# A change to a kernel

A Trainium2 kernel in Tile. Each change is traced through the code before it is run; then its result is given, and at the end why.

## The inputs

From the reference program:

~~~python
D_MODEL = 1024
BATCH = 1
SEQ = 512
DEPTH = 1
GDN_HEADS = 8
GDN_DK = 128
GDN_DV = 128
GDN_CONV = 4
GDN_CHUNK = 64
FOX_HEADS = 8
FOX_DH = 128
FOX_BLOCK = 128
D_FF = 4 * D_MODEL
EPS = 1e-6
GDN_QK_W = GDN_HEADS * GDN_DK
GDN_V_W = GDN_HEADS * GDN_DV
FOX_W = FOX_HEADS * FOX_DH
IN_SPLITS = (GDN_QK_W, GDN_QK_W, GDN_V_W, GDN_V_W, GDN_HEADS, GDN_HEADS,
             FOX_W, FOX_W, FOX_W, FOX_HEADS, D_MODEL, D_MODEL)
N_IN = sum(IN_SPLITS)
kernel_name = "hybrid_gdn_fox_gated_merge_block"
_drawn_inputs = setup_inputs
def setup_inputs(seed: int = 0) -> dict:
    key = jax.random.key(seed)
    ks = jax.random.split(key, 20)
    f32 = jnp.float32
    def nrm(k, shape, fan_in):
        return jax.random.normal(k, shape, f32) * (fan_in ** -0.5)
    def gain(k, shape):
        return 1.0 + 0.02 * jax.random.normal(k, shape, f32)
    dt = jnp.exp(jax.random.uniform(ks[5], (DEPTH, GDN_HEADS), f32,
                                    minval=float(np.log(1e-3)), maxval=float(np.log(1e-1))))
    return {
        "x": jax.random.normal(ks[0], (BATCH, SEQ, D_MODEL), f32),
        "norm_mix_g": gain(ks[1], (DEPTH, D_MODEL)),
        "w_in": nrm(ks[2], (DEPTH, D_MODEL, N_IN), D_MODEL),
        "gdn_conv_w": nrm(ks[3], (DEPTH, GDN_CONV, 2 * GDN_QK_W + GDN_V_W), GDN_CONV),
        "gdn_a_log": jnp.log(jax.random.uniform(ks[4], (DEPTH, GDN_HEADS), f32, minval=1.0, maxval=16.0)),
        "gdn_dt_bias": dt + jnp.log(-jnp.expm1(-dt)),
        "gdn_norm_g": gain(ks[6], (DEPTH, GDN_DV)),
        "fox_q_norm_g": gain(ks[7], (DEPTH, FOX_DH)),
        "fox_k_norm_g": gain(ks[8], (DEPTH, FOX_DH)),
        "fox_f_bias": jax.random.uniform(ks[9], (DEPTH, FOX_HEADS), f32, minval=2.0, maxval=6.0),
        "w_proj_gdn": nrm(ks[10], (DEPTH, GDN_V_W, D_MODEL), GDN_V_W),
        "w_proj_fox": nrm(ks[11], (DEPTH, FOX_W, D_MODEL), FOX_W),
        "w_out": nrm(ks[12], (DEPTH, D_MODEL, D_MODEL), D_MODEL),
        "norm_mlp_g": gain(ks[13], (DEPTH, D_MODEL)),
        "w_up": nrm(ks[14], (DEPTH, D_MODEL, D_FF), D_MODEL),
        "w_down": nrm(ks[15], (DEPTH, D_FF, D_MODEL), D_FF),
    }
def setup_inputs(seed=0):
    import zlib
    import numpy as np
    out = dict(_drawn_inputs(seed))
    spreads = {}
    factors = {'norm_mix_g': 4.378,
     'gdn_norm_g': 8.0,
     'fox_q_norm_g': 8.0,
     'fox_k_norm_g': 8.0,
     'norm_mlp_g': 12.158}
    for name, (base, spread) in spreads.items():
        noise = np.random.default_rng([zlib.crc32(name.encode()), seed]).standard_normal(out[name].shape)
        drawn = base * np.exp(spread * noise) if base else spread * noise
        out[name] = __import__('jax').numpy.asarray(drawn.astype(out[name].dtype))
    for name, factor in factors.items():
        out[name] = (out[name] * factor).astype(out[name].dtype)
    return out
~~~

## The kernel

This version passes the check below. Parts that the changes do not touch are left out, as marked.

~~~python
from contextlib import ExitStack
import concourse.bass as bass
import concourse.tile as tile
from concourse import mybir
from concourse.masks import (make_causal_mask, make_identity,
                             make_lower_triangular, make_upper_triangular)
F32 = mybir.dt.float32
F32R = mybir.dt.float32r
AF = mybir.ActivationFunctionType
ALU = mybir.AluOpType
AX = mybir.AxisListType
PSUM = bass.MemoryType.PSUM
DRAM = bass.MemoryType.DRAM
P = 128
T = 512
D = 1024
KT = D // P
# ... lines 18 to 24 stand in the diff
LA_RAW_MLP = 5
PER_UNIT = 2
PIN = (400, 400, 0)
# ... lines 28 to 33 stand in the diff
LA_RAW = 3
LA_SPLIT = 2
INV_STEP = 2500
def hybrid_block(tc, a, out):
    nc = tc.nc
    ctx = ExitStack()
    cp = ctx.enter_context(tc.tile_pool(name="cp", bufs=1))
    pgp = ctx.enter_context(tc.tile_pool(name="pgp", bufs=NPG))
    wraw = ctx.enter_context(tc.tile_pool(name="wraw", bufs=3))
    whl = ctx.enter_context(tc.tile_pool(name="whl", bufs=4))
    smp = ctx.enter_context(tc.tile_pool(name="smp", bufs=8))
    drp = ctx.enter_context(tc.tile_pool(name="drp", bufs=1, space=DRAM))
    mix = ExitStack()
    cm = mix.enter_context(tc.tile_pool(name="cm", bufs=1))
    rwp = mix.enter_context(tc.tile_pool(name="rwp", bufs=3))
# ... lines 49 to 54 stand in the diff
    n_names = [0]
    def nm(s):
        n_names[0] += 1
        return f"{s}_{n_names[0]}"
    TAGS = {"junk": 2, "proj": 4}
    TAGS_OF = {"relu": "proj", "z": "proj", "sg": "proj", "sq": "junk"}
    FOX_TAGS = ("bias", "p", "pTs")
    def page(dt=F32, s="pg"):
        if s in FOX_TAGS:
            return fxp.tile([P, T], dt, tag=s, name=nm(s))
        tag = TAGS_OF.get(s, s)
        if tag in TAGS:
            return pgp.tile([P, T], dt, tag=tag, name=nm(s), bufs=TAGS[tag])
        return pgp.tile([P, T], dt, tag="pg", name=nm(s))
    KEEP = ("ones", "ident", "c_norm_mlp_g", "ss_h", "r2_h")
    def const(shape, s, dt=F32):
# ... lines 71 to 78 stand in the diff
        return ap.rearrange("p (a b) -> p a b", a=n)
    def bc(ap, n):
        return ap.unsqueeze(2).to_broadcast(list(ap.shape) + [n])
    def cs(c):
        return slice(c * P, (c + 1) * P)
    mm = nc.tensor.matmul
    vec, act, pool = nc.vector, nc.scalar, nc.gpsimd
    def transposes(src, s):
        pt = atps(s)
        for c in range(NCH):
            nc.tensor.transpose(pt[:, cs(c)], src[:, cs(c)], ident)
        return pt
    tasks = []
    def tick():
        for t in list(tasks):
            try:
                next(t)
            except StopIteration:
                tasks.remove(t)
    def finish(*which):
        while any(t in tasks for t in which):
            tick()
    def start(gen):
# ... lines 102 to 114 stand in the diff
    MLP += [(w, 0, p, s_) for w, ps in (("w_o", ORDER[2:]), ("w_u", ORDER[:2])) for p in ps for s_ in range(NSUB)]
    for c in range(NC):
        more = c + 1 < NC
        MLP += [(w, c_, p, s_) for w, c_, p in (
            ("w_u", c, "P5"), ("w_d", c - 1 if more else -1, "P4"), ("w_u", c, "P3"), ("w_u", c, "P6"), ("w_u", c, "P7"),
            ("w_u", c, "P4"), ("w_d", c, "P1"), ("w_d", -1 if more else c - 1, "P4"), ("w_d", c, "P2"), ("w_d", c, "P5"),
            ("w_u", c + 1, "P1"), ("w_d", c, "P3" if more else "P6"), ("w_d", c, "P6" if more else "P3"),
            ("w_u", c + 1, "P2"), ("w_d", c, "P7")) for s_ in range(NSUB) if 0 <= c_ < NC]
    MLP += [("w_d", NC - 1, "P4", s_) for s_ in range(NSUB)]
    FACTOR = {"P1": (0, None), "P2": (3, None), "P5": (1, "P1"), "P6": (2, "P5"), "P3": (2, None), "P7": (1, "P3"),
              "P4": (3, "P6")}
    seq += [(p, (w, c, s_)) for w, c, p, s_ in MLP]
    raws, units = {}, []
    pos = [0]
    factors = {}
    fresh = []
    def load(n):
        nme, i = seq[n]
        if nme in FACTOR:
# ... lines 134 to 140 stand in the diff
                assert seq.index((old, i)) < len(units)
                nc.gpsimd.dma_start(raw, a[w][c, q, s_], accum_op=ALU.add)
            factors[nme, i] = raw
            raws[n] = raw, [slice(0, D)]
            return
        w = 256 if nme == "w_ab" else D
        raw = wraw.tile([P, D], F32, tag="raw", name=nm("raw"))
        cuts = [slice(0, 512), slice(512, D)] if 0 < n < 3 else [slice(0, w)]
        for c in cuts:
            nc.sync.dma_start(raw[:, c], a[nme][i][:, c])
        raws[n] = raw, cuts
    def prefetch_raw(n):
        for m in range(pos[0], min(len(seq), n)):
            if m not in raws:
# ... lines 155 to 161 stand in the diff
            raw, cuts = raws[len(units)]
            hi = whl.tile([P, D], F32R, tag="hi", name=nm("hi"))
            if not units:
                h3 = v3(hi[:, 0:512], KT)
                r3 = v3(raw[:, 0:256], KT)
                act.copy(h3[:, :, 0:32], r3)
                vec.tensor_tensor(h3[:, :, 32:64], r3, h3[:, :, 0:32].bitcast(F32), op=ALU.subtract)
                units.append((hi, None))
                continue
            lo = whl.tile([P, D], F32R, tag="lo", name=nm("lo"))
            for c in cuts:
                act.copy(hi[:, c], raw[:, c])
                vec.tensor_tensor(lo[:, c], raw[:, c], hi[:, c].bitcast(F32), op=ALU.subtract)
            units.append((hi, lo))
    def unit(nme):
# ... lines 177 to 185 stand in the diff
        ps = mmps()
        o = ps[:cols, :]
        for k in range(KT):
            w = hi[:, k * cols:(k + 1) * cols]
            mm(o, w, rhi(k), start=(k == 0), stop=False)
            mm(o, w, rlo(k), start=False, stop=False)
        tick()
        for k in range(KT):
            mm(o, lo[:, k * cols:(k + 1) * cols], rhi(k), start=False, stop=(k == KT - 1))
        return ps
    def split(src, scale=None, dst=None):
        hi, lo = dst or (page(F32R, "hi")[:, :], page(F32R, "lo")[:, :])
        if scale is None:
            act.copy(hi, src)
            vec.tensor_tensor(lo, src, hi.bitcast(F32), op=ALU.subtract)
        else:
            act.activation(hi, src, AF.Copy, scale=scale)
            vec.scalar_tensor_tensor(lo, src, scale, hi.bitcast(F32),
                                     op0=ALU.mult, op1=ALU.subtract)
        return hi, lo
# ... lines 206 to 213 left out
    pw = atps("warm")
    for _ in range(NWARM):
        mm(pw[:, 0:P], ones, ones, start=True, stop=True)
    def small_in(name, shape, eng=None):
# ... lines 218 to 224 left out
    mix_g = small_in("norm_mix_g", [P, KT], nc.gpsimd)
    xt = [page(s="x") for _ in range(KT)]
# ... lines 227 to 275 left out
    def uh(k):
        return uhi[k][:, :]
    def ul(k):
        return ulo[k][:, :]
# ... lines 280 to 286 left out
    for k in range(KT):
# ... lines 288 to 292 left out
        if k:
            vec.tensor_tensor(sqs, sqs, sq, op=ALU.add)
    first = [unit("w_ab"), unit("w_z"), unit("w_z")]
    fps = [mmps() for _ in first]
    for k in range(KT):
        w = first[0][0][:, k * 64:(k + 1) * 64]
        mm(fps[0][:64, :], w, xh(k), start=(k == 0), stop=False)
        mm(fps[0][:64, :], w, xl(k), start=False, stop=(k == KT - 1))
        for (hi, lo), o in zip(first[1:], fps[1:]):
            mm(o, hi[:, cs(k)], xh(k), start=(k == 0), stop=False)
            mm(o, hi[:, cs(k)], xl(k), start=False, stop=False)
            mm(o, lo[:, cs(k)], xh(k), start=False, stop=(k == KT - 1))
    pss = sumsq(sqs)
    def normalise():
# ... lines 307 to 314 stand in the diff
    glo = const([P, NCH, 8], "glo")
    kds = const([P, NCH, H], "kds")
    dec = const([P, NCH, H], "dec")
    nbe = const([P, NCH, H], "nbe")
    cc = const([P, NCH, H], "cc")
    rowd = drp.tile([3, NCH, H, P], F32, tag="rowd", name="rowd")
    def rowc(t):
        return t[:, :].unsqueeze(1).to_broadcast([P, NCH, H])
    def gates(ps):
        abT = page(s="abT")
        act.copy(abT[:64, :], ps[:64, :])
# ... lines 326 to 344 left out
        vec.tensor_scalar(beta, beta, 1.0, None, op0=ALU.add)
        vec.reciprocal(beta, beta)
        zz = const([P, NCH, 16], "zz")
        vec.tensor_scalar(zz, ee, 2.0, None, op0=ALU.add)
        vec.reciprocal(zz, zz)
        vec.tensor_tensor(zz, zz, ee, op=ALU.mult)
        vec.tensor_tensor(ee, zz, zz, op=ALU.mult)
# ... lines 352 to 355 left out
        vec.scalar_tensor_tensor(pp, pp, 1.0, zz, op0=ALU.add, op1=ALU.mult)
        vec.tensor_scalar(yy, yy, 0.0, None, op0=ALU.max)
        vec.scalar_tensor_tensor(gf, pp, 2.0, yy, op0=ALU.mult, op1=ALU.add)
# ... lines 359 to 390 left out
    def row_tile(src, v=None):
        t = rwp.tile([P, T], F32, tag="row", name=nm("row"))
        nc.sync.dma_start(v3(t[:, :], NCH) if v else t, src)
        return t
    def row_page(kind, h):
        return row_tile(rowd[kind, :, h, :].partition_broadcast(P), True)
    G = 4
# ... lines 398 to 402 left out
    def uppers(shape=(P, NCH, P)):
        return upper[:, :].unsqueeze(1).to_broadcast(list(shape))
    def decays(g, box, after=None):
        while after is not None and after in tasks:
# ... lines 407 to 412 left out
                pds[h] = atps("D")
# ... lines 414 to 434 left out
        ps = dense("w_gdn", uh, ul)
        cw = convw[:, h * 3 + j, :]
        y = page(s="conv")
        act.activation(y, ps, AF.Copy, scale=cw[:, 3:4])
# ... lines 439 to 448 left out
    def head(h, AT, q, k, v, box, res):
# ... lines 450 to 453 left out
        vec.tensor_scalar(ss, ss, EPS, None, op0=ALU.add)
        rsq(r, ss)
        vec.tensor_tensor(r2, r, r, op=ALU.mult)
        vec.tensor_tensor(kd, r2, kds[:, :, h], op=ALU.mult)
        vec.tensor_tensor(bv, ss, r, op=ALU.mult)
        vec.tensor_tensor(bv, bv, beta[:, :, h], op=ALU.mult)
        kn = page(s="kn")
# ... lines 461 to 465 left out
        pv = transposes(v, "vtm")
        vb = page(s="vb")
# ... lines 468 to 472 left out
        hi_ = h % G
        pkk = atps("kk")
        for c in range(NCH):
            mm(pkk[:, cs(c)], k[:, cs(c)], k[:, cs(c)], start=True, stop=True)
        for c in range(NCH):
            vec.scalar_tensor_tensor(AT[:, hi_ * NCH + c, :], pkk[:, cs(c)], r2[:, c:c + 1], eb[:, cs(c)],
# ... lines 479 to 482 left out
        for c in range(NCH):
            mm(pkq[:, cs(c)], k[:, cs(c)], q[:, cs(c)], start=True, stop=True)
        am = page(s="am")
        for c in range(NCH):
# ... lines 487 to 493 stand in the diff
        bl = [slice(b * B, (b + 1) * B) for b in range(4)]
        dg = page(s="dg")
        for b in range(4):
            act.copy(v3(dg[bl[b], :], NI), AT[bl[b], :, bl[b]])
        yield
        E_ = sbp.tile([P, B * B], F32, tag="sub", name=nm("E"))
# ... lines 500 to 504 left out
        E3 = v3(E_[:, :], B)
        X3 = v3(X_[:, :], B)
# ... lines 507 to 530 left out
        qs = page(s="Q")
# ... lines 532 to 551 left out
        for j0 in range(0, NI, 8):
            pq = atps("Q6")
            for i in range(8):
                mm(pq[64:128, i * 64:(i + 1) * 64], AT[0:64, j0 + i, 64:128], X2[0:64, j0 + i, :],
# ... lines 556 to 560 left out
            for i in range(8):
                mm(pq[0:64, i * 64:(i + 1) * 64], q6[64:128, i * 64:(i + 1) * 64], AT[64:128, j0 + i, 64:128],
                   start=True, stop=True)
            act.mul(AT[0:64, j0:j0 + 8, 64:128], v3(pq[0:64, :], 8), -1.0)
        yield
# ... lines 566 to 593 stand in the diff
                else:
                    for i in range(G):
                        vec.scalar_tensor_tensor(sn[:, cs(i)], st[:, cs(i)], dec[:, c, g * G + i:g * G + i + 1],
                                                 pS[:, cs(i)], op0=ALU.mult, op1=ALU.add)
# ... lines 598 to 605 stand in the diff
            act.activation(junk, om, AF.Square)
            if c < NCH - 1:
                st = sn
            yield
            so = small(12, "sso")
            vec.tensor_reduce(so[:, 0:4], v3(junk[:, :], G), axis=AX.X, op=ALU.add)
            vec.tensor_scalar(so[:, 4:8], ssqa[:, c, g * G:(g + 1) * G], EPS, EPS * P * P, op0=ALU.add, op1=ALU.mult)
            vec.tensor_tensor(so[:, 0:4], so[:, 0:4], so[:, 4:8], op=ALU.add)
            vec.tensor_scalar(so[:, 0:4], so[:, 0:4], 1.0 / P, None, op0=ALU.mult)
            rsq(so[:, 8:12], so[:, 0:4])
            pool.tensor_tensor(v3(om[:, :], G), v3(om[:, :], G), bc(so[:, 8:12], P), op=ALU.mult)
            nc.sync.dma_start(omd[g * G:(g + 1) * G, :, s].rearrange("h p e -> p h e"), v3(om[:, :], G))
    def group_chain(g, AT, hd, heads):
        while any(t in tasks for t in heads):
            yield
        yield from invert(AT)
# ... lines 622 to 628 stand in the diff
            ys = []
            for j in range(3):
                ys.append(project(h, j))
                tick()
            hts.append(start(head(h, AT, *ys, box, hd)))
# ... lines 634 to 650 stand in the diff
                act.activation(junk, qk[half], AF.Square)
                vec.tensor_reduce(sq[:, 4 * half:4 * half + 4], v3(junk[:, :], 4), axis=AX.X, op=ALU.add)
            vec.tensor_scalar(sq[:, 0:8], sq[:, 0:8], 1.0 / P, EPS, op0=ALU.mult, op1=ALU.add)
            rsq(sq[:, 8:16], sq[:, 0:8])
            for half in range(2):
                t = v3(qk[half][:, :], 4)
# ... lines 657 to 662 left out
            for tb in range(NCH):
                t = qk[tb // 2]
# ... lines 665 to 674 left out
            po = None
            st = {}
            for step in range(NCH + 2):
# ... lines 678 to 696 left out
                if 0 <= i < NCH:
                    n = (i + 1) * P
                    pt, sm = st[i]
# ... lines 700 to 702 left out
                    for c in range(i + 1):
                        nc.tensor.transpose(pT[:, cs(c)], pt[:, cs(c)], ident)
                    pTs = page(s="pTs")
                    act.copy(pTs[:, :n], pT[:, :n])
                    st[i] = pTs
                i = step - 2
                if 0 <= i < NCH:
# ... lines 710 to 716 stand in the diff
            nc.sync.dma_start(obd[h], o)
    def fox_pair(hp):
        vts = ([], [])
        for pn in range(3):
            us = [unit("w_fox"), unit("w_fox")]
            pg2 = [page(s="fqk"), page(s="fqk")]
            for t2 in range(2):
                ps = mmps("fx")
                for tb in (2 * t2, 2 * t2 + 1):
                    o = ps[:, (tb % 2) * 256:(tb % 2 + 1) * 256]
                    for k in range(KT):
                        w = us[k // 4][0][:, (k % 4) * 256:(k % 4 + 1) * 256]
                        mm(o, uhi[k][:, cs(tb)], w, start=(k == 0), stop=False)
                        mm(o, ulo[k][:, cs(tb)], w, start=False, stop=False)
                    for k in range(KT):
                        mm(o, uhi[k][:, cs(tb)], us[k // 4][1][:, (k % 4) * 256:(k % 4 + 1) * 256], start=False,
                           stop=(k == KT - 1))
                    if tb % 2 == 0:
                        tick()
                if pn < 2:
                    act.copy(pg2[t2], ps)
                else:
                    for j in range(2):
                        (vec.tensor_copy if j else act.copy)(
                            v3(pg2[j][:, 2 * t2 * P:(2 * t2 + 2) * P], 2), v3(ps[:, :], 2)[:, :, cs(j)])
                tick()
# ... lines 743 to 750 stand in the diff
    zd = drp.tile([H, P, T], F32, tag="zd", name="zd")
    def zgate(h):
        if h < 2:
            ps = fps[1 + h]
        elif h < NZX:
            ps = dense("w_z", xh, xl)
        else:
            ps = dense("w_z", uh, ul)
        z = page(s="proj")
        if h < NZX:
            vec.tensor_tensor(z, ps, rb, op=ALU.mult)
            ps = z
        act.activation(z, ps, AF.Silu)
        nc.sync.dma_start(zd[h], z)
        tick()
    for h in range(NZ1):
# ... lines 767 to 787 stand in the diff
            z = page(s="z")
            nc.sync.dma_start(z, zd[h])
            zs.append(z)
            if h % 4 == 3:
                yield
        for h in range(H):
            while h >= G and ch1 in tasks:
                yield
            om = row_tile(omd[h])
            yield
            pt = transposes(om, "omT")
            vec.scalar_tensor_tensor(zs[h], pt, gdn_g, zs[h], op0=ALU.mult, op1=ALU.mult)
# ... lines 800 to 823 stand in the diff
    accp = ctx.enter_context(tc.tile_pool(name="accp", bufs=NACC))
    def accpage(s):
        return accp.tile([P, T], F32, tag="acc", name=nm(s))
    def quarters(s):
        return [{(i, j): page(s=s) for j in range(2) for i in range(2)} for _ in range(NSUB)]
    def of_half(pg_, f):
        return pg_[:, f * 256:(f + 1) * 256]
# ... lines 831 to 837 left out
    pvec, pact, ppe = [Pinned(eng, pin) for eng, pin in zip((vec, act, nc.tensor), pins)]
    later = []
    SUMS = (("P5", "a"), ("P5", "b"), ("P6", "a"), ("P3", "a"), ("P3", "b"), ("P6", "b"), ("P7", "a"), ("P7", "b"),
            ("P4", "a"), ("P4", "b"))
    def form_task(q, res, p, s_, steps):
        if "a" in steps:
# ... lines 844 to 854 left out
                    pvec.tensor_tensor(x, res["P5", s_, "x"], q[0, 0], op=ALU.subtract)
                else:
                    pvec.tensor_tensor(x, q[0, 1], res["P6", s_, "x"], op=ALU.add)
            hi = page(F32R, "shi")
            pact.copy(hi, x)
            res[p, s_, "x"], res[p, s_, "hi"] = x, hi
        if "b" in steps:
            hi = res[p, s_, "hi"]
            lo = page(F32R, "slo")
            pvec.tensor_tensor(lo, res[p, s_, "x"], hi[:, :].bitcast(F32), op=ALU.subtract)
            res[p, s_] = hi, lo
    def forms_later(qs, res, steps, parts=range(NSUB), front=False):
        new = [(form_task, qs[s_], res, p, s_, st) for p, st in steps for s_ in parts]
        later[:] = new + later if front else later + new
    def cost(task):
        f, *args = task
        if f is count:
            return 0
        return 0 if f is form_task and args[2] in ("P1", "P2", "P4") and args[4] == "a" else 1
    def next_task():
        f, *args = later.pop(0)
# ... lines 876 to 887 stand in the diff
        sg = mg[n]
        vec.tensor_tensor(sg, ps, sg, op=ALU.mult)
        for i in range(2):
            pool.tensor_tensor(of_half(merged[s_][i, j], f), of_half(sg, i), of_half(ma[n], i), op=ALU.add)
        if n == 3:
            forms_later(merged, mforms, (("P1", "a"), ("P1", "b"), ("P2", "a"), ("P2", "b")) + SUMS[:6], (0,))
        for _ in range(2 if n >= 4 else 0):
            next_task()
    forms_later(merged, mforms, (("P1", "a"), ("P1", "b"), ("P2", "a"), ("P2", "b")) + SUMS[:6], (1,))
    forms_later(merged, mforms, SUMS[6:])
    psx.close()
    pat = ctx.enter_context(tc.tile_pool(name="pall", bufs=8, space=PSUM))
    BANKS = {"P1": ("U", True), "P2": ("W", True), "P5": ("V", True), "P6": ("U", False), "P3": ("V", False),
             "P7": ("U", False), "P4": ("U", False)}
    accs = [[accpage("acc") for _ in range(2)] for _ in range(NCH)]
    for tb in range(NCH):
        for l in range(2):
            nc.sync.dma_start(accs[tb][l], a["x"][tb][:, l * T:(l + 1) * T])
    banks_of, left = {}, {}
    def apart(w, c):
        return w == "w_o" or (w, c) == ("w_d", NC - 1)
    def banks(w, c, p, s_):
        b, first = ("X", True) if apart(w, c) and p == "P4" else BANKS[p]
        if first and s_ == 0:
            banks_of[w, c, b] = [atps("mlp"), atps("mlp")]
        return banks_of[w, c, b], first
    def tokens_product(c, p, s_, form, ps, first):
        whi, wlo = units[pos[0] - 1]
        shi, slo = form
        for t in range(2):
            for f in range(2):
                wh, wl = whi[:, f * T:(f + 1) * T], wlo[:, f * T:(f + 1) * T]
# ... lines 920 to 924 left out
    def add_task(acc, ps, op, by=None):
# ... lines 926 to 933 left out
    def add_product(w, c, p, ps, done):
        add, sub = ALU.add, ALU.subtract
        for i, l, op in {"P1": [(0, 0, add)], "P2": [(0, 0, add)], "P5": [(1, 1, add)], "P3": [(0, 1, add)],
                         "P6": [(0, 1, sub)], "P7": [(1, 1, sub)] + ([(1, 0, add)] if apart(w, c) else []),
                         "P4": [(1, 0, add)]}[p]:
            for t in range(2):
                tb = 2 * i + t
# ... lines 941 to 947 left out
    before = []
# ... lines 949 to 993 left out
    def blocks_product(c, p, s_, forms, ps, first):
        whi, wlo = units[pos[0] - 1]
        for j in range(2):
            for f in range(2):
                o = of_half(ps[s_], f)
                for part, wx in ((0, whi), (1, whi), (0, wlo)):
                    for kb in (2 * j, 2 * j + 1):
                        ppe.matmul(o, wx[:, (2 * kb + f) * P:(2 * kb + f + 1) * P], of_half(forms[j][part], kb % 2),
                                   start=first and f == 0 and part == 0 and wx is whi and kb == 0,
                                   stop=wx is wlo and kb == 3, skip_group_check=True)
    def give(i, l):
        for tb in (2 * i, 2 * i + 1):
            nc.sync.dma_start(out[tb][:, l * T:(l + 1) * T], accs[tb][l])
    MADE = {"P2": (("P1", "a"), ("P1", "b")), "P6": (("P2", "a"), ("P2", "b")), "P4": SUMS}
    evicted = []
    for k, (w, c, p, s_) in enumerate(MLP):
        for pin, first in zip(pins, PIN):
            pin[0] = k >= first
        used = 0
        for f, *args in before:
            f(*args)
        del before[:]
        n = pos[0]
        pos[0] += 1
        new = range(len(units), min(len(seq), n + 1 + LA_MLP))
        for m in new:
            hi, lo = whl.tile([P, D], F32R, tag="hi", name=nm("hi")), whl.tile([P, D], F32R, tag="lo", name=nm("lo"))
            pact.copy(hi, raws[m][0])
            units.append((hi, lo))
        for f, *args in evicted:
            f(*args)
            used += f is add_task or (f is evict and args[0] in ("P2", "P6", "P7"))
        for m in new:
            hi, lo = units[m]
            pvec.tensor_tensor(lo, raws[m][0], hi[:, :].bitcast(F32), op=ALU.subtract)
        prefetch_raw(n + 1 + LA_RAW_MLP)
        prefetch_new(n + 1 + LA_NEW)
        res = {"w_o": mforms, "w_u": hforms}.get(w) or mlp[c][1]
        needs = [(p, s_)] if w != "w_u" else [(p, j) for j in range(NSUB)]
        while any(k not in res for k in needs) or later and used + cost(later[0]) <= (3 if w == "w_o" else 3 if w == "w_u" and c == 0 else PER_UNIT):
            used += cost(later[0])
            next_task()
        ps, first = banks(w, c, p, s_)
        if w == "w_u":
            if p == "P1" and s_ == 0:
                mlp[c] = quarters("act"), {}
            qs, forms = mlp[c]
# ... lines 1041 to 1047 left out
        else:
            tokens_product(c, p, s_, res[p, s_], ps, first)
            done = h_done if w == "w_o" else give if c == NC - 1 else lambda i, l: None
# ... lines 1051 to 1055 left out
def _layout(inputs):
    import numpy as np
    f = {k: np.asarray(v) for k, v in inputs.items()}
    c = np.ascontiguousarray
    def units(w):
        n = w.shape[1] // P
        return c(w.reshape(KT, P, n, P).transpose(2, 1, 0, 3).reshape(n, P, D))
# ... lines 1063 to 1065 left out
    o["xT"] = c(x.T.reshape(KT, P, T))
    ab = np.zeros((D, 32), w.dtype)
    ab[:, 0:16] = w[:, 4096:4112]
    ab[:, 16:24] = w[:, 7184:7192]
    o["w_ab"] = c(ab.reshape(KT, P, 32).transpose(1, 0, 2).reshape(1, P, KT * 32))
# ... lines 1071 to 1087 stand in the diff
    def tokens_quarters(w):
        n = w.shape[0] // D
        wq = w.reshape(n, 2, 2, 2, P, 2, T)
        return c(np.stack([wq[:, :, j, :, :, l] for j, l in quarters], 1).transpose(0, 1, 2, 4, 3, 5)
                 .reshape(n, 4, 2, P, D))
    o["w_o"] = tokens_quarters(f["w_out"][0])
    o["w_d"] = tokens_quarters(f["w_down"][0])
    wq = f["w_up"][0].reshape(2, 2, 2, P, 4, 2, 2, 2, P)
    o["w_u"] = c(np.stack([wq[:, j, :, :, :, :, l] for j, l in quarters], 0)
                 .transpose(4, 0, 5, 3, 1, 2, 6, 7).reshape(4, 4, 2, P, D))
    o["x"] = c(x.reshape(NCH, P, D))
    o["norm_mix_g"] = c(f["norm_mix_g"][0].reshape(KT, P).T)
    o["norm_mlp_g"] = c(f["norm_mlp_g"][0].reshape(KT, P).T)
# ... lines 1101 to 1103 left out
    for n in ("gdn_norm_g", "fox_q_norm_g", "fox_k_norm_g"):
        o[n] = c(f[n][0].reshape(P, 1))
    return o
def kernel(**inputs):
    import numpy as np
# ... lines 1109 to 1115 stand in the diff
    with tile.TileContext(nc, schedule_with_timeline_sim=True) as tc:
        hybrid_block(tc, aps, out)
    r = _run(nc, [arrays], core_ids=[0])
    return np.asarray(r.results[0]["out"]).reshape(1, T, D)
~~~

## The check

Each version is built for the chip and then run in the instruction-level simulator with its race detector on. The run must end, and the outputs must be finite and agree with the reference within bounds. A version can fail by a data race, a semaphore race, a deadlock, NaN or inf, wrong values, a read of memory that it has not written, or a refusal by the build. The simulator fills memory that was never written with NaN and refuses most reads of bytes that still belong to an earlier tile. Tile gives a tile its slot at its first write; tiles of one tag take their slots in the order in which the code first writes them, while other ready work may be reordered; a deadlock over slots is found when the kernel is built.

## Change 1, to the kernel above

~~~diff
--- before.py
+++ after.py
@@ -18,7 +18,7 @@
 H = 8
 NCH = T // P
 EPS = 1e-6
-NPG = 50
+NPG = 53
 NACC = 12
 NB21 = 2
 LA_MLP = 3
@@ -28,6 +28,7 @@
 NMM = 3
 NZX = 5
 DC = 2
+NFW = 2
 NWARM = 10
 NZ1 = 5
 LA_NEW = 7
@@ -49,6 +50,7 @@
     atp = mix.enter_context(tc.tile_pool(name="atp", bufs=1))
     sbp = mix.enter_context(tc.tile_pool(name="sbp", bufs=1))
     fxp = mix.enter_context(tc.tile_pool(name="fxp", bufs=2))
+    swp = mix.enter_context(tc.tile_pool(name="swp", bufs=2))
     psx = ExitStack()
     pmm = psx.enter_context(tc.tile_pool(name="pmm", bufs=NMM, space=PSUM))
     pat = psx.enter_context(tc.tile_pool(name="pat", bufs=8 - NMM, space=PSUM))
@@ -71,8 +73,14 @@
         return (cp if s in KEEP else cm).tile(shape, dt, tag=s, name=s)
     def small(n, s="sm"):
         return smp.tile([P, n], F32, tag="sm", name=nm(s))
-    def mmps(s="mm"):
-        return pmm.tile([P, T], F32, tag="mm", name=nm(s))
+    mmfree = [f"mm{i}" for i in range(NMM)]
+    def mmps(s="mm", keep=False):
+        tag = mmfree.pop(0)
+        t = pmm.tile([P, T], F32, tag=tag, name=nm(s), bufs=1)
+        if keep:
+            return t, tag
+        mmfree.append(tag)
+        return t
     def atps(s="at"):
         return pat.tile([P, T], F32, tag="at", name=nm(s))
     def v3(ap, n):
@@ -102,13 +110,16 @@
         tasks.append(gen)
         return gen
     seq = [("w_ab", 0)] + [("w_z", i) for i in range(NZ1)]
-    for g in range(2):
-        if g:
-            seq += [("w_z", i) for i in range(NZ1, H)]
-        seq += [("w_gdn", g * 12 + i) for i in range(12)]
-        seq += [("w_fox", g * 12 + i) for i in range(12)]
-    seq += [("w_ga", i) for i in range(KT)] + [("w_pg", i) for i in range(KT)]
-    seq += [("w_gb", i) for i in range(KT)] + [("w_pf", i) for i in range(KT)]
+    seq += [("w_gdn", i) for i in range(12)] + [("w_fox", i) for i in range(12)]
+    seq += [("w_z", i) for i in range(NZ1, H - 1)] + [("w_gdn", 12 + i) for i in range(12)]
+    NST = 7
+    STREAM = [("P1", 0), ("P2", 0), ("P5", 0), (None, 0), ("P3", 0), ("P6", 0)]
+    STREAM += [e for c in range(1, NST)
+               for e in (("P1", c), ("P2", c), ("P7", c - 1), ("P5", c), ("P4", c - 1), ("P3", c), ("P6", c))]
+    STREAM += [(None, 1), ("P7", NST - 1), (None, 2), ("P4", NST - 1)]
+    OTHER = (("w_z", H - 1), ("w_pg", 0), ("w_pg", 1))
+    seq += [(p, ("w_st", c, 0)) if p else OTHER[c] for p, c in STREAM]
+    seq += [("w_pg", i) for i in range(2, KT)] + [("w_pf", i) for i in range(KT)]
     NC, NSUB = 4, 2
     ORDER = ("P1", "P2", "P5", "P3", "P6", "P7", "P4")
     MLP = [("w_o", 0, p, s_) for p, s_ in (("P1", 0), ("P2", 0), ("P1", 1), ("P2", 1))]
@@ -134,7 +145,10 @@
             w, c, s_ = i
             q, old = FACTOR[nme]
             if old is None:
-                raw = fresh[2 if nme == "P2" else s_].tile([P, D], F32, tag="raw", name=nm("draw"))
+                if w == "w_st":
+                    raw = (swp if nme == "P1" else wraw).tile([P, D], F32, tag="raw", name=nm("sraw"))
+                else:
+                    raw = fresh[2 if nme == "P2" else s_].tile([P, D], F32, tag="raw", name=nm("draw"))
                 nc.sync.dma_start(raw, a[w][c, q, s_])
             else:
                 raw = factors[old, i]
@@ -155,7 +169,7 @@
                 load(m)
     def prefetch_new(n):
         for m in range(pos[0], min(len(seq), n)):
-            if m not in raws and seq[m][0] in FACTOR and FACTOR[seq[m][0]][1] is None and fresh:
+            if fresh and m not in raws and seq[m][0] in FACTOR and FACTOR[seq[m][0]][1] is None and seq[m][1][0] != "w_st":
                 load(m)
     def prefetch_split(n):
         while len(units) < min(len(seq), n):
@@ -177,9 +191,9 @@
         n = pos[0]
         assert seq[n][0] == nme, (seq[n], nme)
         pos[0] += 1
+        prefetch_split(n + 1 + LA_SPLIT)
         prefetch_raw(n + 1 + LA_RAW)
         prefetch_new(n + 1 + LA_NEW)
-        prefetch_split(n + 1 + LA_SPLIT)
         return units[n]
     def dense(nme, rhi, rlo, cols=P):
         hi, lo = unit(nme)
@@ -307,8 +321,41 @@
         for k in range(KT):
             pool.tensor_tensor(xt[k], xt[k], rb, op=ALU.mult)
             split(xt[k], mix_g[:, k:k + 1], dst=(uh(k), ul(k)))
+            nc.sync.dma_start(ud[k], xt[k])
             if k % 2:
                 yield
+    ud = drp.tile([KT, P, T], F32, tag="ud", name="ud")
+    uforms = {}
+    for k in range(4):
+        for p, kb, i in (("P1", k, 0), ("P2", k + 4, 0), ("P4", k + 4, 1)):
+            uforms[p, k] = uh(kb)[:, i * 256:(i + 1) * 256], ul(kb)[:, i * 256:(i + 1) * 256]
+    def factors_u():
+        lo, hi = slice(0, 256), slice(256, 512)
+        for part in range(2):
+            c = {}
+            for k in (2 * part, 2 * part + 1, 2 * part + 4, 2 * part + 5):
+                c[k] = page(s="ux")
+                nc.sync.dma_start(c[k], ud[k])
+            yield
+            yield
+            for k in c:
+                act.activation(c[k], c[k], AF.Copy, scale=mix_g[:, k:k + 1])
+            s1, s2 = page(s="ux"), page(s="ux")
+            for p in ("P5", "P7", "P6", "P3"):
+                yield
+                x = s1 if p == "P5" else s2
+                for f in range(2):
+                    k = 2 * part + f
+                    o = slice(f * 256, f * 256 + 256)
+                    in0, in1, op = {"P7": (c[k][:, lo], c[k][:, hi], ALU.subtract),
+                                    "P5": (c[k][:, hi], c[k + 4][:, hi], ALU.subtract),
+                                    "P6": (s1[:, o], c[k][:, lo], ALU.subtract),
+                                    "P3": (c[k + 4][:, lo], s2[:, o], ALU.add)}[p]
+                    vec.tensor_tensor(x[:, o], in0, in1, op=op)
+                xh_, xl_ = split(x)
+                for f in range(2):
+                    o = slice(f * 256, f * 256 + 256)
+                    uforms[p, 2 * part + f] = xh_[:, o], xl_[:, o]
     beta = const([P, NCH, H], "beta")
     gf = const([P, NCH, 16], "gf")
     ghi = const([P, NCH, 8], "ghi", F32R)
@@ -487,7 +534,8 @@
             vec.scalar_tensor_tensor(am[:, cs(c)], pkq[:, cs(c)], r2[:, c:c + 1], em[:, cs(c)],
                                      op0=ALU.mult, op1=ALU.mult)
         pool.tensor_tensor(q, q, er, op=ALU.mult)
-        res[hi_] = (k, q, kn, vb, am)
+        for kind, t in enumerate((k, q, kn, vb, am)):
+            nc.sync.dma_start(res[kind, :, :, hi_, :].rearrange("c p e -> p c e"), v3(t[:, :], NCH))
     HB = B // 2
     x_id = const([P, B * HB], "x_id")
     def invert(AT):
@@ -566,28 +614,40 @@
     vec.transpose(x_id[:, :].rearrange("p (r c) -> p c r", c=HB),
                   blk_id[:, :].unsqueeze(2).to_broadcast([P, B, NI]))
     def scan(g, AT, hd):
+        def fetch(kind, c):
+            t = page(s="hd")
+            nc.sync.dma_start(v3(t[:, :], G), hd[kind, c])
+            return t
         st = None
+        ks, vs = None, fetch(3, 0)
+        kns, ams = fetch(2, 0), fetch(4, 0)
+        yield
         for c in range(NCH):
             s = cs(c)
             if c > 0:
+                qs, ams = fetch(1, c), fetch(4, c)
+                if c < NCH - 1:
+                    kns = fetch(2, c)
                 pw = atps("w")
                 for i in range(G):
-                    mm(pw[:, cs(i)], hd[i][0][:, s], st[:, cs(i)], start=True, stop=True)
+                    mm(pw[:, cs(i)], ks[:, cs(i)], st[:, cs(i)], start=True, stop=True)
                 for i in range(G):
-                    r = hd[i][3][:, s]
+                    r = vs[:, cs(i)]
                     vec.scalar_tensor_tensor(r, pw[:, cs(i)], nbe[:, c, g * G + i:g * G + i + 1], r,
                                              op0=ALU.mult, op1=ALU.add)
                 yield
             pv = atps("v")
             for i in range(G):
-                mm(pv[:, cs(i)], AT[:, i * NCH + c, :], hd[i][3][:, s], start=True, stop=True)
+                mm(pv[:, cs(i)], AT[:, i * NCH + c, :], vs[:, cs(i)], start=True, stop=True)
             vn = page(s="vn")
             act.copy(vn, pv)
+            if c < NCH - 1:
+                ks, vs = fetch(0, c + 1), fetch(3, c + 1)
             yield
             if c < NCH - 1:
                 pS = atps("S")
                 for i in range(G):
-                    mm(pS[:, cs(i)], hd[i][2][:, s], vn[:, cs(i)], start=True, stop=True)
+                    mm(pS[:, cs(i)], kns[:, cs(i)], vn[:, cs(i)], start=True, stop=True)
                 sn = page(s="st")
                 if c == 0:
                     vec.tensor_copy(sn, pS)
@@ -598,8 +658,8 @@
             po = atps("o")
             for i in range(G):
                 if c > 0:
-                    mm(po[:, cs(i)], hd[i][1][:, s], st[:, cs(i)], start=True, stop=False)
-                mm(po[:, cs(i)], hd[i][4][:, s], vn[:, cs(i)], start=(c == 0), stop=True)
+                    mm(po[:, cs(i)], qs[:, cs(i)], st[:, cs(i)], start=True, stop=False)
+                mm(po[:, cs(i)], ams[:, cs(i)], vn[:, cs(i)], start=(c == 0), stop=True)
             om = page(s="om")
             act.copy(om, po)
             junk = page(s="junk")
@@ -622,7 +682,7 @@
         yield from scan(g, AT, hd)
     def gdn_group(g, box):
         AT = atp.tile([P, NI, P], F32, tag="AT", name=nm("AT"))
-        hd = [None] * G
+        hd = drp.tile([5, NCH, P, G, P], F32, tag=f"hd{g}", name=f"hd{g}")
         hts = []
         for i in range(G):
             h = g * G + i
@@ -634,17 +694,14 @@
         return start(group_chain(g, AT, hd, hts))
     fq = []
     hold = [False]
+    taken = [0]
     def fox_worker():
-        done = 0
-        while done < H:
-            if done >= len(fq):
+        while taken[0] < H:
+            if taken[0] >= len(fq) or hold[0]:
                 yield
                 continue
-            if hold[0]:
-                yield
-                continue
-            h, qk, vt = fq[done]
-            done += 1
+            h, qk, vt = fq[taken[0]]
+            taken[0] += 1
             sq = small(16, "fss")
             for half in range(2):
                 junk = page(s="junk")
@@ -710,7 +767,7 @@
                     if po is None:
                         po = atps("fo")
                     for c in range(i + 1):
-                        mm(po[:, cs(i)], vt[0][:, cs(c)], st[i][:, cs(c)], start=(c == 0), stop=(c == i))
+                        mm(po[:, cs(i)], vt[c], st[i][:, cs(c)], start=(c == 0), stop=(c == i))
                 yield
             o = page(s="ob")
             act.copy(o, po)
@@ -743,8 +800,82 @@
             if pn < 2:
                 fq.append((2 * hp + pn, pg2, vts[pn]))
             else:
-                vts[0].append(pg2[0])
-                vts[1].append(pg2[1])
+                for v, x in zip(vts, pg2):
+                    v += [x[:, cs(c)] for c in range(NCH)]
+    def stream(parts, others):
+        bank = {}
+        def to(c, i, l, b, op=None):
+            for f, x in enumerate(parts[c][1](i, l)):
+                n = x.shape[-1]
+                ps = bank[c, b][0][:, f * n:(f + 1) * n]
+                if op is None:
+                    act.copy(x, ps)
+                else:
+                    vec.tensor_tensor(x, x, ps, op=op)
+        for p, c in STREAM:
+            if p is None:
+                others[c]()
+                continue
+            hi, lo = unit(p)
+            b = {"P2": "W", "P5": "V", "P3": "V"}.get(p, "U")
+            first = (c, b) not in bank
+            if first:
+                bank[c, b] = mmps("st", keep=True)
+            for t in range(2):
+                o = bank[c, b][0][:, t * 256:(t + 1) * 256]
+                for x, j in ((hi, 0), (hi, 1), (lo, 0)):
+                    for k in range(4):
+                        u = uforms[p, k][j]
+                        u, w = ((u[:, cs(t)], x[:, k * 256:(k + 1) * 256]) if parts[c][0] else
+                                (x[:, (2 * k + t) * P:(2 * k + t + 1) * P], u))
+                        mm(o, u, w, start=first and t == 0 and k == 0 and j == 0 and x is hi, stop=x is lo and k == 3,
+                           skip_group_check=True)
+            done = parts[c][2]
+            if p == "P1":
+                to(c, 0, 0, "U")
+            elif p == "P2":
+                to(c, 0, 0, "W", ALU.add)
+            elif p == "P5":
+                to(c, 1, 1, "V")
+            elif p == "P3":
+                to(c, 0, 1, "V")
+            elif p == "P6":
+                to(c, 0, 1, "U", ALU.subtract)
+            elif p == "P7":
+                to(c, 1, 1, "U", ALU.subtract)
+                done(1)
+            else:
+                to(c, 1, 0, "U")
+                done(0)
+            if p in ("P2", "P3", "P4"):
+                mmfree.append(bank[c, b][1])
+            tick()
+    def fox_chunk(l0, l1):
+        ps = {}
+        def pages(i, l):
+            if (i, l) not in ps:
+                ps[i, l] = page(s="fqk")
+            return [ps[i, l]]
+        def done(l):
+            h, v = (l0, l1)[l]
+            x = [ps[i, l] for i in range(2)]
+            if h is None:
+                for j in range(2):
+                    v[j].extend(x[tb // 2][:, tb % 2 * 256 + j * P:tb % 2 * 256 + (j + 1) * P] for tb in range(NCH))
+            else:
+                fq.append((h, x, v))
+        return True, pages, done
+    def gate_chunk(part, dram):
+        ps = {}
+        def pages(i, l):
+            for f in range(2):
+                if (l, f) not in ps:
+                    ps[l, f] = page(s="sg")
+            return [ps[l, f][:, i * 256:(i + 1) * 256] for f in range(2)]
+        def done(l):
+            for f in range(2):
+                nc.sync.dma_start(dram[4 * part + 2 * l + f], ps[l, f])
+        return False, pages, done
     gt = start(gates(fps[0]))
     tick()
     tick()
@@ -767,21 +898,22 @@
         zgate(h)
     box = {}
     start(decays(0, box, gt))
-    fw = start(fox_worker())
+    fws = [start(fox_worker())]
     ch0 = gdn_group(0, box)
     fox_pair(0)
     fox_pair(1)
     start(decays(1, box, ch0))
-    for h in range(NZ1, H):
+    fu = start(factors_u())
+    for h in range(NZ1, H - 1):
         zgate(h)
     hold[0] = True
     ch1 = gdn_group(1, box)
     hold[0] = False
-    fox_pair(2)
-    fox_pair(3)
+    finish(fu)
+    fws += [start(fox_worker()) for _ in range(1, NFW)]
     def lst(ts_, j):
         return lambda k: ts_[k][j]
-    oa, sga = [], []
+    oa = []
     def gate_gdn():
         zs = []
         for h in range(H):
@@ -800,24 +932,31 @@
             oa.append(split(zs[h]))
             yield
     gg = start(gate_gdn())
-    for h in range(H):
-        ps = dense("w_ga", uh, ul)
-        sg = page(s="sga")
-        act.copy(sg, ps)
-        sga.append(sg)
-        tick()
-    finish(gg)
-    ma = []
-    finish(fw)
-    for n in range(KT):
-        act.activation(sga[n], sga[n], AF.Sigmoid)
-    for n in range(KT):
+    gad = drp.tile([KT, P, T], F32, tag="gad", name="gad")
+    gbd = drp.tile([KT, P, T], F32, tag="gbd", name="gbd")
+    sga, ma, mg = [], [], []
+    def gates_in(dram, to):
+        for n in range(KT):
+            to.append(page(s="sg"))
+            nc.sync.dma_start(to[n], dram[n])
+            act.activation(to[n], to[n], AF.Sigmoid)
+    def merge_gdn():
+        if not sga:
+            finish(gg, *fws)
+            gates_in(gad, sga)
         ps = dense("w_pg", lst(oa, 0), lst(oa, 1))
+        n = len(ma)
         vec.tensor_tensor(sga[n], ps, sga[n], op=ALU.mult)
         ma.append(sga[n])
         tick()
+    v45, v67 = ([], []), ([], [])
+    parts = [fox_chunk((None, v45), (4, v45[0])), fox_chunk((6, v67[0]), (5, v45[1])), fox_chunk((7, v67[1]), (None, v67))]
+    parts += [gate_chunk(i, d) for d in (gad, gbd) for i in range(2)]
+    stream(parts, (lambda: zgate(H - 1), merge_gdn, merge_gdn))
+    while len(ma) < KT:
+        merge_gdn()
+    gates_in(gbd, mg)
     obs = [split(row_tile(obd[h])) for h in range(H)]
-    mg = []
     mix.close()
     fresh[:] = [wraw, ctx.enter_context(tc.tile_pool(name="draw", bufs=3)),
                 ctx.enter_context(tc.tile_pool(name="draw2", bufs=NB21))]
@@ -876,12 +1015,6 @@
         f(*args)
     merged = quarters("m")
     mforms = {}
-    for n in range(KT):
-        ps = dense("w_gb", uh, ul)
-        sg = page(s="sgb")
-        act.activation(sg, ps, AF.Sigmoid)
-        mg.append(sg)
-        tick()
     for n in range(KT):
         s_, j, f = n // 4, n // 2 % 2, n % 2
         ps = dense("w_pf", lst(obs, 0), lst(obs, 1))
@@ -1071,17 +1204,21 @@
     qkv = w[:, 0:3072].reshape(D, 3, H, P).transpose(0, 2, 1, 3).reshape(D, 3072)
     o["w_gdn"] = units(qkv)
     o["conv"] = c(f["gdn_conv_w"][0].reshape(4, 3, H, P).transpose(3, 2, 1, 0).reshape(P, 24, 4))
-    fx = w[:, 4112:7184].reshape(D, 3, H // 2, 2, P)
+    fx = w[:, 4112:7184].reshape(D, 3, H, P)
     pan = []
-    for hp in range(H // 2):
-        for j in range(2):
-            pan.append(np.concatenate([fx[:, 0, hp, j], fx[:, 1, hp, j]], axis=1))
-        pan.append(np.concatenate([fx[:, 2, hp, 0], fx[:, 2, hp, 1]], axis=1))
-    pan = np.stack(pan)
-    o["w_fox"] = c(pan.reshape(12, 2, 4, P, 256).transpose(0, 1, 3, 2, 4).reshape(24, P, D))
+    for hp in range(2):
+        for h in (2 * hp, 2 * hp + 1):
+            pan.append(np.concatenate([fx[:, 0, h], fx[:, 1, h]], axis=1))
+        pan.append(np.concatenate([fx[:, 2, 2 * hp], fx[:, 2, 2 * hp + 1]], axis=1))
+    o["w_fox"] = c(np.stack(pan).reshape(6, 2, 4, P, 256).transpose(0, 1, 3, 2, 4).reshape(12, P, D))
+    q, k, v = [[fx[:, j, h] for h in range(H)] for j in range(3)]
+    st = [np.concatenate(b, axis=1) for b in
+          ((v[4], v[5], q[4], k[4]), (q[6], k[6], q[5], k[5]), (q[7], k[7], v[6], v[7]))]
+    st += [w[:, n + T * i:n + T * i + T] for n in (7192, 8216) for i in range(2)]
+    st = np.stack(st).reshape(7, 2, 4, P, 2, 256)
+    o["w_st"] = c(np.stack([st[:, j, :, :, l] for j, l in ((0, 0), (0, 1), (1, 1), (1, 0))], 1)
+                  .transpose(0, 1, 3, 2, 4).reshape(7, 4, 1, P, D))
     o["w_z"] = units(w[:, 3072:4096])
-    o["w_ga"] = units(w[:, 7192:8216])
-    o["w_gb"] = units(w[:, 8216:9240])
     o["w_pg"] = units(f["w_proj_gdn"][0])
     o["w_pf"] = units(f["w_proj_fox"][0])
     quarters = ((0, 0), (0, 1), (1, 1), (1, 0))
@@ -1109,7 +1246,7 @@
     import concourse.bacc as _bacc
     from concourse.bass_utils import run_bass_kernel_spmd as _run
     arrays = _layout(inputs)
-    nc = _bacc.Bacc("TRN2", target_bir_lowering=False, num_devices=1)
+    nc = _bacc.Bacc("TRN2", target_bir_lowering=False, num_devices=1, dynamic_dma_scratch_size=8192)
     aps = {n: nc.dram_tensor(n, v.shape, mybir.dt.from_np(v.dtype), kind="ExternalInput").ap()
            for n, v in arrays.items()}
     out = nc.dram_tensor("out", (NCH, P, D), F32, kind="ExternalOutput").ap()
~~~

### Trace

1. Hunks, in order.
- `NPG` goes from 50 to 53, and `NFW = 2` is new.
- New pool `swp`: 2 slots of 4 KiB.
- `mmps` now uses tags `mm0`..`mm2` with one slot each, and the list `mmfree` rotates them.
- `seq` drops `w_ga`, `w_gb` and half of `w_fox`, and gains STREAM. `w_z` 7 and `w_pg` 0, 1 are put inside STREAM.
- `load` takes `w_st` raws from `swp` or `wraw`. `prefetch_new` skips `w_st`. `unit` splits before it loads.
- `ud` (DRAM), `uforms` and `factors_u` are new.
- `hd` becomes a DRAM tile, and `scan` fetches pages from it.
- `fox_worker` shares `taken`. `vt` becomes a list of slices.
- `stream`, `fox_chunk` and `gate_chunk` are new. `gad` and `gbd` are DRAM. `gates_in` and `merge_gdn` are new, and pages with `s="sg"` are used.
- The host layouts of `w_fox` and `w_st` change. The DMA scratch is set to 8192.

2. PSUM space. `NMM` is 3, so there are three tags of one slot each, plus `8 - NMM` = 5 slots of `at`. Each [128, 512] fp32 tile is one 2 KiB bank, so 8 banks are used, the number that the Trainium skill's page "PSUM — Partial Sum Buffer" gives.

3. SBUF space. `NPG` adds 3 × 2 KiB and `swp` adds 2 × 4 KiB, 14 KiB in all. The smaller scratch may return 8 KiB. Constants and some tiles of the pools are left out, so the total cannot be formed.

4. `unit` order. At position n the split runs to n+3 and needs raws up to n+2. The previous call loaded up to index n+2 (`n + 1 + LA_RAW` with n-1). Index n+3 is then loaded. Is the assertion for P5 met? In STREAM, P5 of chunk 0 is two places after P1. When P5 is loaded as n+3, P1 is n+1 and `len(units)` is n+3, so it holds. For c = 1 the order is P1, P2, P7, P5, a distance of three, and it holds again. P7, P6 and P4 stand further from their parents. The preload before n = 0 is in omitted lines.

5. `mmfree` in the stream. Call the list [a, b, c]. P1 keeps a. P2 keeps b and frees it, giving [c, b]. P5 keeps c, leaving [b]. `zgate(7)` pops b and appends it. P3 finishes V and frees c, giving [b, c]. P6 uses U. P1 of chunk 1 pops b while U of chunk 0 still holds a. P2 pops and frees c. P7 uses a. P5 of chunk 1 takes c, `V`. P4 frees a. The list never runs empty here.

6. The accumulation flags within a bank. `start` is set only for `first and t == 0 and k == 0 and j == 0 and x is hi`. The bank's bits are cleared once, and the second half (t = 1) finds its bits clear and overwrites. Later products in the same bank have `first` false and accumulate. This is the idiom the "PSUM" page allows: `first_mm` on the first matmul only, with disjoint columns.

7. `factors_u`: `ud` is written in `normalise` before the split, without the gain, and `AF.Copy` with `scale=mix_g[:, k:k + 1]` restores it. P6 reads `s1`, which P5 wrote. P3 reads `s2`, which P6 has just overwritten. That is the chain s1 = u12 − u22, s2 = s1 − u11, then u21 + s2, and `split` consumes each. `finish(fu)` precedes the stream, so `uforms` is filled.

8. `zd[7]`. Is it written before `gate_gdn` reads it? `gg = start(gate_gdn())` precedes `stream`. The tick after P1 of chunk 0 runs heads 0..3, to `if h % 4 == 3: yield`. The tick after P2 issues `nc.sync.dma_start(z, zd[h])` for h = 4..7. `zgate(H - 1)` is `(None, 0)`, the fourth entry, after P5. So the read of `zd[7]` is traced before its only write. Tile then orders the write behind the read, and the read gets bytes nobody wrote. This is a real fault at run time.

9. Slots for the new `"sg"` pages. `page` does `tag = TAGS_OF.get(s, s)`, and the unchanged table says `"sg": "proj"`, with `TAGS = {"junk": 2, "proj": 4}`. So every `page(s="sg")` takes one of four `proj` slots, not one of the 53 `pg` slots. The removed code used `"sga"` and `"sgb"`, which are in neither table and went to `pg`.

10. Who holds them? `gates_in(gad, sga)` makes eight pages, n = 0..7. `merge_gdn` multiplies into `sga[n]` and appends the same tile to `ma`. `ma[n]` is last read in the `w_pf` loop: `of_half(sg, i), of_half(ma[n], i)` with `sg = mg[n]`. So `sga[0]`..`sga[3]` fill the four slots and are not released until that loop. `sga[4]` needs one of them.

11. Can `sga[0]` be released first? Its last reader needs `mg[0]`, written by `gates_in(gbd, mg)`, again `s="sg"` and tag `proj`. In code order `mg[0]` is first written after `sga[4]`..`sga[7]`. The cycle is: `sga[4]` waits for the release of `sga[0]`; that waits for the add reading `mg[0]`; `mg[0]` waits for its turn behind `sga[4]`. Reordering other ready work does not help, because eight `ma` tiles must live at once in four slots.

12. Did the earlier eight `z` pages live on four slots lawfully? Yes: `zs[0]` is consumed by its own `split(zs[h])`, which needs no later `z`, so slots rotate. The new `sga` tiles have no such early consumer.

13. A second cycle sits at `zgate(7)`. Its `z` page follows `zs[4]`..`zs[7]` in tag `proj`, so it waits for `split(zs[4])`, traced after P1 of chunk 1. That split's `pg` pages follow chunk 1's `fqk` pages in slot order, whose copy waits for bank b (step 5), held until the Silu writes that `z`. This also closes on itself.

14. Remaining places. `w_st` is (7, 4, 1, P, D), indexed `a[w][c, q, s_]` with `s_` 0, which fits. `hd` is written as [NCH, P, G, P] per kind and fetched as `hd[kind, c]`, which matches `v3(t, G)`.

15. Weighing. The unwritten `zd[7]` would show in the simulator. The slot cycles in `proj` hold on every schedule and are met earlier, when the build assigns slots. The forecast is a deadlock over slots at build.

Verdict before the run: it deadlocks (chance of passing: 3 in 100).

### Result

The version deadlocked.

~~~text
DeadlockException: Deadlock detected!
Tile sraw_879_4870 (needed by I-4871, InstDMACopy from kernel.py::152) is waiting for a slot of tag 'raw' of pool 'wraw' (bufs=3); all of that tag's slots are held by sraw_759_4191, sraw_798_4373, sraw_845_4689.
Tile st_735_4068 (needed by I-4069, InstMatmult from kernel.py::831) is waiting for a slot of tag 'mm0' of pool 'pmm' (bufs=1); all of that tag's slots are held by mm_680_3828.
Tile z_664_3763 (needed by I-3764, InstDMACopy from kernel.py::921) is waiting for a slot of tag 'proj' of pool 'pgp' (bufs=4); all of that tag's slots are held by z_654_3713, z_655_3715, z_662_3759, z_663_3761.
Tile sraw_862_4797 (needed by I-4798, InstDMACopy from kernel.py::152) is waiting for a slot of tag 'raw' of pool 'swp' (bufs=2); all of that tag's slots are held by sraw_679_3826, sraw_787_4319.
Tile bias_822_4583 (needed by I-4584, InstActivation from kernel.py::741) is waiting for a slot of tag 'bias' of pool 'fxp' (bufs=2); all of that tag's slots are held by bias_800_4401, bias_809_4481.
Tile st_776_4267 (needed by I-4268, InstMatmult from kernel.py::831) is waiting for a slot of tag 'mm1' of pool 'pmm' (bufs=1); all of that tag's slots are held by st_750_4140.
Tile row_986_5373 (needed by I-5374, InstDMACopy from kernel.py::440) is waiting for a slot of tag 'row' of pool 'rwp' (bufs=3); all of that tag's slots are held by row_764_4232, row_852_4749, row_868_4839.
Tile hi_796_4369 (needed by I-4371, InstTensorCopy from kernel.py::187) is waiting for a slot of tag 'hi' of pool 'whl' (bufs=4); all of that tag's slots are held by hi_701_3925, hi_748_4135, hi_774_4262, hi_785_4315.
If the tiles on a line above must be live at the same time, raise bufs= for their tag or give some of them another tag.
  line 1253, in kernel: with tile.TileContext(nc, schedule_with_timeline_sim=True) as tc:
~~~

## Trying a fix

Step 13 holds: z_664 waits behind z_654, z_655, z_662 and z_663 in proj, and mm_680 keeps mm0 from st_735. Steps 8 and 11 name two faults still behind it. So `zgate(H - 1)` must precede `gate_gdn`, and `gates_in` must leave proj.

~~~diff
--- before.py
+++ after.py
@@ -112,11 +112,11 @@
     seq = [("w_ab", 0)] + [("w_z", i) for i in range(NZ1)]
     seq += [("w_gdn", i) for i in range(12)] + [("w_fox", i) for i in range(12)]
-    seq += [("w_z", i) for i in range(NZ1, H - 1)] + [("w_gdn", 12 + i) for i in range(12)]
+    seq += [("w_z", i) for i in range(NZ1, H)] + [("w_gdn", 12 + i) for i in range(12)]
     NST = 7
-    STREAM = [("P1", 0), ("P2", 0), ("P5", 0), (None, 0), ("P3", 0), ("P6", 0)]
+    STREAM = [("P1", 0), ("P2", 0), ("P5", 0), ("P3", 0), ("P6", 0)]
     STREAM += [e for c in range(1, NST)
                for e in (("P1", c), ("P2", c), ("P7", c - 1), ("P5", c), ("P4", c - 1), ("P3", c), ("P6", c))]
-    STREAM += [(None, 1), ("P7", NST - 1), (None, 2), ("P4", NST - 1)]
-    OTHER = (("w_z", H - 1), ("w_pg", 0), ("w_pg", 1))
+    STREAM += [(None, 0), ("P7", NST - 1), (None, 1), ("P4", NST - 1)]
+    OTHER = (("w_pg", 0), ("w_pg", 1))
     seq += [(p, ("w_st", c, 0)) if p else OTHER[c] for p, c in STREAM]
     seq += [("w_pg", i) for i in range(2, KT)] + [("w_pf", i) for i in range(KT)]
@@ -905,5 +905,5 @@
     start(decays(1, box, ch0))
     fu = start(factors_u())
-    for h in range(NZ1, H - 1):
+    for h in range(NZ1, H):
         zgate(h)
     hold[0] = True
@@ -938,5 +938,5 @@
     def gates_in(dram, to):
         for n in range(KT):
-            to.append(page(s="sg"))
+            to.append(page(s="sga"))
             nc.sync.dma_start(to[n], dram[n])
             act.activation(to[n], to[n], AF.Sigmoid)
@@ -953,5 +953,5 @@
     parts = [fox_chunk((None, v45), (4, v45[0])), fox_chunk((6, v67[0]), (5, v45[1])), fox_chunk((7, v67[1]), (None, v67))]
     parts += [gate_chunk(i, d) for d in (gad, gbd) for i in range(2)]
-    stream(parts, (lambda: zgate(H - 1), merge_gdn, merge_gdn))
+    stream(parts, (merge_gdn, merge_gdn))
     while len(ma) < KT:
         merge_gdn()
~~~

All of `zd` is now written before `gate_gdn` starts, and no gate page inside the stream holds a bank behind `zs`. P6 of chunk 0 stays two places after P5, so the load assertion holds. The sixteen `gates_in` pages go to `pg` once most `uforms` pages are free. The risk is `pg` itself: 32 pages of `uhi`, `ulo` and `uforms`, up to 16 of `oa`, and fox and scan pages share 53 slots, which the first deadlock could hide. Chance of passing: 57 in 100.

The patched version passed the check.

The run confirms the patch in the simulator; it was not run on a chip. It cures the slot fault and gives up the place of `w_z` 7 between P5 and P3; starting `gate_gdn` after `zgate(H - 1)` inside the stream was another place to try. "stays two places" is false: it was three. "no gate page" is false: `gate_chunk` keeps `proj`, behind `zs`. "32 pages" rests on left-out lines. No hunk was tested alone.

## Why change 1 failed

The deciding rule, that tiles of one tag are first written in code order, comes from the check's description. Here the ring needs two tags and a bank: a `z` page waits for a split whose `pg` pages come after an `fqk` page, and that one waits for a product whose own `proj` page comes after the `z` pages. In the original passing kernel all `zgate` calls preceded `gate_gdn`.

On a chip. The build stops while the instructions are being ordered, so no program exists and nothing reaches a chip.

The trace in hindsight. The trace's forecast was right. Step 13 decided it: it has the reported ring, though the first wait is `zs[6]` on `zs[2]`, two pages before the `zgate` page on `zs[4]`. The split traced right after P1 of chunk 1 is that of `zs[2]`, and that of `zs[4]` comes after P4 of chunk 0 at the earliest. Step 12, "needs no later `z`", is said of `zs[0]` and does not carry over to `zs[2]` here. Step 5, "never runs empty", is false: after P5 of chunk 1 `mmfree` is [], though nothing pops before P4 refills it. Step 4, "P7, P6 and P4 stand further", is false: P6 is three after P5, as P5 is after P1 for c = 1, and the last P7 is three after P3.

The `sga` cycle of steps 9 to 11 is real in code but lies later in tag order (not run alone); in the patched version `page(s="sga")` removes it. The unwritten `zd[7]` of step 8 (not run alone) is gone because `zgate(H - 1)` is called before `gate_gdn` starts. Step 7's "before the split" is false: `nc.sync.dma_start(ud[k], xt[k])` stands after `split`, which does not write `xt[k]`, so the values are the same. Steps 3 and 4 leaned partly on left-out lines.

To carry over. When the order of the work that takes pages of one tag changes, list the tag's first writes in traced order, and check that no page's release depends, through other tags and PSUM banks too, on a later page of that tag that cannot get its slot before that release.
